# A change to a kernel

A Trainium2 kernel in Tile for eight cores. Each change is traced through the code before it is run; then its result is given, and at the end why.

## The inputs

From the reference program:

~~~python
D_MODEL = 1024
BATCH = 1
SEQ = 1024
DEPTH = 2
GRID_W = 64
CTX_LEN = 256
N_MIXERS = 4
MIX_CONV = 0
MIX_POOL = 1
MIX_MLA = 2
MIX_CHUNK = 3
BRANCH = D_MODEL
EPS = 1e-6
CONV_WIDTH = 31
POOL_WINDOWS = (2, 4, 8, 16)
POOL_GROUP = BRANCH // len(POOL_WINDOWS)
MLA_HEADS = D_MODEL // 128
MLA_NOPE = 128
MLA_ROPE = 64
MLA_V = 128
MLA_Q_RANK = 3 * D_MODEL // 8
MLA_KV_RANK = D_MODEL // 4
MLA_KVC = MLA_KV_RANK + MLA_ROPE
MLA_SCALE = (MLA_NOPE + MLA_ROPE) ** -0.5
ROPE_THETA = 10000.0
Q_BLOCK = 128
CHUNK = 128
CHUNK_GROUPS = 8
CHUNK_GC = BRANCH // CHUNK_GROUPS
kernel_name = 'hybrid_interleaved_diffusion_block'
_drawn_inputs = setup_float32
def setup_float32(seed: int = 0) -> dict:
    key = jax.random.key(0)
    ks = iter(jax.random.split(key, 40))
    def nrm(shape, s):
        return jax.random.normal(next(ks), shape, jnp.float32) * s
    nA, nB, nC, nD = (_n_layers_of(k) for k in range(N_MIXERS))
    D, E = D_MODEL, BRANCH
    HQK = MLA_HEADS * (MLA_NOPE + MLA_ROPE)
    HKV = MLA_HEADS * (MLA_NOPE + MLA_V)
    HV = MLA_HEADS * MLA_V
    return {
        'x': nrm((BATCH, SEQ, D), 1.0),
        'c': nrm((BATCH, D), 1.0),
        'ctx': nrm((BATCH, CTX_LEN, D), 1.0),
        'c_ctx': nrm((D,), 1.0),
        'norm_g': 1.0 + nrm((DEPTH, D), 0.05),
        'w_mod': nrm((DEPTH, D, 3 * D), 0.5 * D ** -0.5),
        'b_mod': nrm((DEPTH, 3 * D), 0.01),
        'cv_w_in': nrm((nA, D, 3 * E), D ** -0.5),
        'cv_dw': nrm((nA, CONV_WIDTH, E), CONV_WIDTH ** -0.5),
        'cv_db': nrm((nA, E), 0.01),
        'cv_ln_g': 1.0 + nrm((nA, E), 0.05),
        'cv_ln_b': nrm((nA, E), 0.01),
        'cv_w_out': nrm((nA, E, D), E ** -0.5),
        'pl_w_in': nrm((nB, D, 2 * E), D ** -0.5),
        'pl_w_grp': nrm((nB, len(POOL_WINDOWS), POOL_GROUP, POOL_GROUP), POOL_GROUP ** -0.5),
        'pl_scale': 1.0 + nrm((nB, E), 0.05),
        'pl_w_out': nrm((nB, E, D), E ** -0.5),
        'ml_w_in': nrm((nC, D, MLA_KVC + MLA_Q_RANK + HV), D ** -0.5),
        'ml_q_norm': 1.0 + nrm((nC, MLA_Q_RANK), 0.05),
        'ml_kv_norm': 1.0 + nrm((nC, MLA_KV_RANK), 0.05),
        'ml_w_uq': nrm((nC, MLA_Q_RANK, HQK), MLA_Q_RANK ** -0.5),
        'ml_w_ukv': nrm((nC, MLA_KV_RANK, HKV), MLA_KV_RANK ** -0.5),
        'ml_nope_norm': 1.0 + nrm((nC, 2, MLA_NOPE), 0.05),
        'ml_rope_norm': 1.0 + nrm((nC, 2, MLA_ROPE), 0.05),
        'ml_w_out': nrm((nC, HV, D), HV ** -0.5),
        'ch_w_in': nrm((nD, D, 3 * E), D ** -0.5),
        'ch_ln_g': 1.0 + nrm((nD, E), 0.05),
        'ch_ln_b': nrm((nD, E), 0.01),
        'ch_w_s': nrm((nD, CHUNK_GROUPS, CHUNK, CHUNK), CHUNK ** -0.5),
        'ch_b_s': 1.0 + nrm((nD, CHUNK, CHUNK_GROUPS), 0.05),
        'ch_w_out': nrm((nD, E, D), E ** -0.5),
    }
def setup_float32(seed=0):
    import zlib
    import numpy as np
    out = dict(_drawn_inputs(seed))
    spreads = {}
    factors = {'norm_g': 3.738,
     'b_mod': 6.801,
     'cv_db': 8.0,
     'cv_ln_g': 8.0,
     'cv_ln_b': 33.185,
     'pl_scale': 6.262}
    for name, (base, spread) in spreads.items():
        noise = np.random.default_rng([zlib.crc32(name.encode()), seed]).standard_normal(out[name].shape)
        drawn = base * np.exp(spread * noise) if base else spread * noise
        out[name] = jnp.asarray(drawn.astype(out[name].dtype))
    for name, factor in factors.items():
        out[name] = (out[name] * factor).astype(out[name].dtype)
    return out
def setup_inputs():
    return {k: jnp.asarray(v).astype(jnp.bfloat16) for k, v in setup_float32(0).items()}
~~~

## The kernel

This version passes the check below.

~~~python
import numpy as np
import ml_dtypes
import concourse.bass as bass
from concourse import mybir
from concourse.libnrt import PhysicalAddress, get_dma_mask_from_physical, logical_to_physical_core_id
BF = mybir.dt.bfloat16
F32 = mybir.dt.float32
ACT = mybir.ActivationFunctionType
ALU = mybir.AluOpType
AX = ("core_a", "core_b", "hbm")
EPS = 1e-6
P = 128
H = 144
def input_shard_spec():
    return {
        "x": (None, AX, None),
        "w_mod": (None, None, AX),
        "b_mod": (None, AX),
        "cv_dw": (None, None, AX),
        "cv_db": (None, AX),
    }
def _consts():
    bf = ml_dtypes.bfloat16
    cm = np.zeros((P, 256), np.float32)
    cm[:, :P] = np.eye(P)
    cm[np.arange(P), P + np.arange(P) % 32] = 1
    L = 1024
    tab = np.zeros((8, P, 544), np.float32)
    for core in range(8):
        t = core * P + np.arange(P)
        for g in range(4):
            h = 1 << g
            tab[core, :, g * P:(g + 1) * P] = 1.0 / (np.minimum(t + h, L) - np.maximum(t - h, 0))
        for w in range(2):
            i = core * P - 8 + 16 * w + np.arange(P)
            tab[core, :, 512 + w] = (i >= 0) & (i < L)
        tab[core, :, 530 + core] = 1
        for i in range(8):
            if core > 0:
                tab[core, (core - 1) * 16 + 8 + i, 514 + i] = 1
            if core < 7:
                tab[core, (core + 1) * 16 + i, 522 + i] = 1
    return cm.astype(bf), tab.reshape(8 * P, 544).astype(bf)
def kernel(tc, ins, outs):
    nc = tc.nc
    out = outs[0]
    cm_np, tab_np = _consts()
    cm_d = nc.inline_tensor(cm_np, name="cmask")
    tab_d = nc.inline_tensor(tab_np, name="ctab")
    G8 = [list(range(8))]
    V, S, T, PL = nc.vector, nc.scalar, nc.tensor, nc.gpsimd
    dma = nc.sync.dma_start
    dma2 = nc.scalar.dma_start
    pools = [tc.tile_pool(name="sb", bufs=1), tc.tile_pool(name="ps", bufs=8, space=bass.MemoryType.PSUM)]
    sb, pp = [p.__enter__() for p in pools]
    def st(shape, dt=BF, name=None, tag=None):
        return sb.tile(shape, dt, name=name, tag=tag or name)
    def ps(dt=F32, name="psb"):
        return pp.tile([P, 512 if dt == F32 else 1024], dt, name=name, tag="ps")
    def after(a, b, sync=False):
        cls = mybir.DependencyClass.Sync if sync else mybir.DependencyClass.NoSync
        tc.add_manual_dep(a.ins, b.ins.name, mybir.DependencyInfo(cls, mybir.DependencyReason.DATA), reason="order")
        return a
    vrc = st([8, P], BF, "vrc")
    vra = st([22, P], BF, "vra")
    cm = st([P, 256], BF, "cm")
    xo = st([P, 1024], BF, "xo")
    wm = [st([P, 8, 384], BF, f"wm{i}") for i in range(2)]
    wmr = [ins["w_mod"][i].rearrange("(k p) n -> p k n", p=P) for i in range(2)]
    dma(out=xo[:], in_=ins["x"][0])
    dma2(out=cm[:], in_=cm_d[:, :])
    dma(out=wm[0][:], in_=wmr[0])
    dma(out=vrc[:], in_=ins["c"][0].rearrange("(k p) -> k p", p=P))
    ident = cm[:, 0:P]
    mask = cm[:, P:P + 32]
    ones = st([P, P], BF, "ones")
    V.memset(ones[:], 1.0)
    onesf = st([P, P], F32, "onesf")
    PL.memset(onesf[:], 1.0)
    nhalf = st([P, 2], F32, "nhalf")
    V.memset(nhalf[:], -0.5)
    warm = st([P, 1], BF, "warm")
    S.activation(warm[:], ones[:, 0:1], ACT.Silu)
    dma(out=vra[0:16, :], in_=ins["norm_g"][:, :].rearrange("a (k p) -> (a k) p", p=P))
    dma(out=vra[16:22, :], in_=ins["b_mod"][:, :].rearrange("a (m p) -> (a m) p", p=P))
    xe = st([16, 1024], BF, "xe")
    pid = nc.sync.partition_id()
    w0 = st([P, 8, 3, P], BF, "w0")
    wi = ins["cv_w_in"][0].rearrange("(k p) n -> p k n", p=P)
    def load_w0(j):
        return dma(out=w0[:, :, j, :], in_=wi[:, :, bass.ds(pid * P + j * 1024, P)])
    load_w0(1)
    dma(out=xe[0:8, :], in_=ins["x"][0, 0:8, :])
    dma(out=xe[8:16, :], in_=ins["x"][0, 120:128, :])
    vrb = st([32, P], BF, "vrb")
    PL.memset(vrb[:], 0.0)
    dwr = st([31, P], BF, "dwr")
    dma(out=dwr[:], in_=ins["cv_dw"][0])
    dma(out=vrb[0:8, :], in_=ins["cv_ln_g"][0].rearrange("(k p) -> k p", p=P))
    dma(out=vrb[8:16, :], in_=ins["cv_ln_b"][0].rearrange("(k p) -> k p", p=P))
    dma(out=vrb[24:25, :], in_=ins["cv_db"][:, :])
    marks = st([P, 16], BF, "marks")
    nmark = [0]
    def mark():
        n = nmark[0]
        nmark[0] += 1
        return after(PL.memset(marks[0:1, n:n + 1], 0.0), cc.last_trigger)
    xg = [st([P, 8, 2, P], BF, f"xg{i}") for i in range(4)]
    modg = [st([P, 8, 3], F32, f"modg{i}") for i in range(2)]
    edg = st([P, 1024], BF, "edg")
    sgr = st([P, 8, H], BF, "sgr")
    yrx = st([P, 8, H + 4], BF, "yrx")
    V.memset(yrx[:], 1.0)
    yr = yrx[:, :, 2:H + 2]
    gtb = st([P, 8, P], BF, "gtb")
    shared = xg + modg + [edg, sgr, yrx, gtb]
    ctx = tc.collective(replica_groups=G8, shared_outs=[t[:] for t in shared], sems=len(shared) + 4)
    cc = ctx.__enter__()
    sem = {id(t): s for t, s in zip(shared, cc.sems)}
    fsem = cc.sems[len(shared):]
    def gather(dst, src, pat):
        inc = cc.remote_dma_broadcast_einops(dst[:], src, remote_sem=sem[id(dst)], repeat=pat)
        cc.wait_inc(sem[id(dst)], inc, acquire=[dst[:]])
        return mark()
    def a2a(dst, src_tile):
        src = src_tile[:]
        src = bass.AP(src.tensor, src.offset, [list(src.ap[0]), [P, 8], [1, H]])
        view = dst[:, :, 2:H + 2] if dst is yrx else dst[:]
        inc = cc.remote_dma_broadcast_einops(view, src, remote_sem=sem[id(dst)],
                                             rearrange="R p S f -> S p R f")
        cc.wait_inc(sem[id(dst)], inc, acquire=[dst[:]])
        return mark()
    def spin(n, src, dep=None, w=512):
        pj = ps(F32, "pj")
        for _ in range(n):
            r = T.matmul(pj[:, 0:w], ident, src, start=True, stop=True)
            if dep is not None:
                after(r, dep)
        return r
    ss2 = st([P, 2], F32, "ss2")
    ssx = st([P, 1], F32, "ssx")
    junk = st([P, 512], BF, "junk")
    junk2 = st([P, 512], BF, "junk2")
    S.activation(junk[:], xo[:, 0:512], ACT.Square, scale=1.0 / 32, accum_out=ss2[:, 0:1])
    V.scalar_tensor_tensor(junk2[:], xo[:, 512:1024], 1.0 / 1024, xo[:, 512:1024], ALU.mult, ALU.mult, accum_out=ss2[:, 1:2])
    rx = st([P, 1], F32, "rx")
    rxo = V.scalar_tensor_tensor(rx[:], ss2[:, 0:1], EPS, ss2[:, 1:2], ALU.add, ALU.add)
    PL.tensor_tensor(rx[:], rx[:], nhalf[:, 0:1], ALU.pow)
    xh = st([P, 1024], BF, "xh")
    xs = st([P, 8, P], BF, "xs")
    xT = st([P, 8, H], BF, "xT")
    tpx = ps(BF, "tpx")
    pch = [None]
    def pc(r):
        if pch[0] is not None:
            after(r, pch[0])
        pch[0] = r
        return r
    def warmup(n, w):
        pj = ps(F32, "pj")
        for _ in range(n):
            pc(T.matmul(pj[:, 0:w], ident, xo[:, 0:w], start=True, stop=True))
    for k in range(8):
        t = T.transpose(tpx[:, k * P:(k + 1) * P], xo[:, k * P:(k + 1) * P], ident)
        if k == 0:
            after(t, rxo, True)
        pc(t)
    warmup(1, 256)
    def prep_x(i):
        c = slice(256 * i, 256 * i + 256)
        V.tensor_scalar(xh[:, c], xo[:, c], rx[:], None, ALU.mult)
        tp = ps(BF, "tp")
        for j in range(2):
            pc(T.transpose(tp[:, j * P:(j + 1) * P], xh[:, (2 * i + j) * P:(2 * i + j + 1) * P], ident))
        return tp
    def send_x(i, tp, dep=None):
        r = (S.copy if i == 1 else V.tensor_copy)(xs[:, 2 * i:2 * i + 2, :].rearrange("p k f -> p (k f)"), tp[:, 0:256])
        if dep is not None:
            after(r, dep, True)
        return gather(xg[i], xs[:, 2 * i:2 * i + 2, :], "R p k f -> S p R k f")
    cp0 = send_x(0, prep_x(0))
    warmup(1, 256)
    tv = ps(BF, "tv")
    pc(T.transpose(tv[:, 0:8], vrc[:, :], ident[0:8, 0:8]))
    vecc = st([P, 8], F32, "vecc")
    V.tensor_copy(vecc[:], tv[:, 0:8])
    tva = ps(BF, "tva")
    pc(T.transpose(tva[:, 0:22], vra[:, :], ident[0:22, 0:22]))
    sc_ = st([P, 8], BF, "silc")
    vec = st([P, 22], F32, "vec")
    V.tensor_copy(vec[:], tva[:, 0:22])
    silc = S.activation(sc_[:], vecc[:], ACT.Silu)
    after(S.copy(xT[:, :, 8:136], tpx[:, :].rearrange("p (k f) -> p k f", k=8)), silc)
    tp1 = prep_x(1)
    tp2 = prep_x(2)
    mods = [st([P, 3], F32, f"mods{i}") for i in range(2)]
    def mod(i, w, dep=None, vdep=None):
        pm = ps(F32, "pm")
        for m in range(3):
            for k in range(8):
                r = T.matmul(pm[:, 32 * m:32 * m + w], wm[i][:, k, m * P:(m + 1) * P], sc_[:, k:k + 1].broadcast_to([P, w]),
                             start=k == 0, stop=k == 7, skip_group_check=True)
                if dep is not None:
                    after(r, dep)
                else:
                    pc(r)
                    if m == 1 and k == 7:
                        pmm1 = r
        if vdep is not None:
            return pm
        m = V.tensor_tensor(mods[i][:], pm[:, 0:96:32], vec[:, 16 + 3 * i:19 + 3 * i], ALU.add)
        gather(modg[i], mods[i][:], "R p m -> S p R m")
        return (r if dep is not None else pmm1), m
    def mod_vec(i, dep=None):
        A = st([P, 8], F32, f"A{i}")
        mg = modg[i][:].rearrange("p r m -> p (r m)")
        a = V.scalar_tensor_tensor(A[:], mg[:, 8:16], 1.0, vec[:, 8 * i:8 + 8 * i], ALU.add, ALU.mult)
        if dep is not None:
            after(a, dep)
        return A, mg[:, 0:8], mg[:, 16:24]
    pmm, modv = mod(0, 24)
    A0, sh0, gt0 = mod_vec(0)
    after(load_w0(0), pmm, True)
    tp3 = prep_x(3)
    send_x(1, tp1, modv)
    send_x(2, tp2, modv)
    cp3 = send_x(3, tp3, modv)
    edgm = gather(edg, xe[:], "R p f -> S (R p) f")
    after(load_w0(2), cp3, True)
    warmup(1, 512)
    pdw = ps(F32, "pdw")
    for p in range(4):
        for j in range(4):
            pc(T.matmul(pdw[32 * p:32 * p + 32, 8 * j:8 * j + 8], dwr[:, 32 * j:32 * j + 32], ident[0:31, p:32:4],
                        start=True, stop=True, tile_position=(0, 32 * p), skip_group_check=True))
    warmup(4, 512)
    lasttp = pch[0]
    after(dma(out=wm[1][:], in_=wmr[1]), cp3, True)
    tab = st([P, 544], BF, "tab")
    vrs = st([1, 1024], BF, "vrs")
    after(dma(out=vrs[:], in_=ins["pl_scale"][:, :]), cp3, True)
    after(dma(out=tab[:], in_=tab_d[bass.ds(pid * P, P), :]), cp3, True)
    sel = tab[:, 514:530]
    wo0 = st([P, 8, 1024], BF, "wo0")
    wo1 = st([P, 8, 1024], BF, "wo1")
    wpl = st([P, 8, 2048], BF, "wpl")
    wgrp = st([P, 4, 2, 256], BF, "wgrp")
    wo0r = ins["cv_w_out"][0].rearrange("(k p) n -> p k n", p=P)
    wo1r = ins["pl_w_out"][0].rearrange("(k p) n -> p k n", p=P)
    wplr = ins["pl_w_in"][0].rearrange("(k p) n -> p k n", p=P)
    for k0, k1 in ((0, 4), (4, 8)):
        after(dma(out=wo0[:, k0:k1, :], in_=wo0r[:, k0:k1, :]), cp3, True)
    sh0b = st([P, 8], BF, "sh0b")
    V.tensor_copy(sh0b[:], sh0)
    w0s = st([P, 3, 8, P], BF, "w0s")
    def scale_w0(j, k0=0, k1=8):
        for k in range(k0, k1):
            w = (PL if j == 2 else V).tensor_scalar(w0s[:, j, k, :], w0[:, k, j, :], A0[:, k:k + 1], None, ALU.mult)
            if j == 2:
                after(w, edgm)
        return w
    bias0 = st([P, 3], F32, "bias0")
    scale_w0(1)
    lasts0 = scale_w0(0)
    pin = [[ps(F32, "pin") for _ in range(2)] for _ in range(2)]
    pl = [lasttp]
    def inproj(j, h, i, kks=(0, 1)):
        for kk in kks:
            k = 2 * i + kk
            pl[0] = after(T.matmul(pin[h][j][:, :], w0s[:, j, k, :], xg[i][:, 4 * h:4 * h + 4, kk, :], start=k == 0, stop=k == 7),
                          pl[0])
        return pl[0]
    pb0 = ps(F32, "pb0")
    def bias_mm(n, j, dep):
        for k in range(8):
            m = T.matmul(pb0[:, n:n + 1], w0[:, k, j, :], sh0b[:, k:k + 1], start=k == 0, stop=k == 7, skip_group_check=True)
            after(m, dep)
        return m
    for h in range(2):
        r = inproj(1, h, 0)
    tvb = ps(BF, "tvb")
    after(T.transpose(tvb[:, 0:32], vrb[:, :], ident[0:32, 0:32]), r)
    pinb = bias_mm(0, 1, r)
    for h in range(2):
        pin0 = inproj(0, h, 0)
    pin1 = bias_mm(2, 0, pin0)
    for j, h, i, kks in ((1, 0, 1, (0, 1)), (0, 0, 1, (0, 1)), (1, 1, 1, (0, 1)), (0, 1, 1, (0, 1)),
                         (1, 0, 2, (0, 1)), (0, 0, 2, (0,)), (1, 0, 3, (0, 1)), (0, 0, 2, (1,)), (0, 0, 3, (0, 1)),
                         (1, 1, 2, (0, 1)), (1, 1, 3, (0, 1)), (0, 1, 2, (0,))):
        lastb1 = inproj(j, h, i, kks)
    V.tensor_scalar(bias0[:, 0:1], pb0[:, 0:1], 0.5, None, ALU.mult)
    V.tensor_copy(bias0[:, 2:3], pb0[:, 2:3])
    vecb = st([P, 32], F32, "vecb")
    V.tensor_copy(vecb[:], tvb[:, 0:32])
    lng, lnb, db = vecb[:, 0:8], vecb[:, 8:16], vecb[:, 24:25]
    dwt = st([P, 4, 8], BF, "dwt")
    S.copy(dwt[:].rearrange("p j q -> p (j q)"), pdw[:, 0:32])
    w4 = st([P, 4, 8, 32], BF, "w4")
    for j in range(4):
        after(V.tensor_tensor(w4[:, j], dwt[:, j, :].unsqueeze(2).broadcast_to([P, 8, 32]),
                              mask.unsqueeze(1).broadcast_to([P, 8, 32]), ALU.mult), lasts0)
    YW = 1024 + 32
    y4 = st([P, 4, YW], BF, "y4")
    PL.memset(y4[:, :, 0:16], 0.0)
    PL.memset(y4[:, :, 1024:YW], 0.0)
    th = st([P, 1024], BF, "th")
    ygp = st([P, 4 + 1024 + 8], BF, "ygp")
    PL.memset(ygp[:, 0:4], 0.0)
    PL.memset(ygp[:, 1028:1036], 0.0)
    sgp = st([P, 1024 + 16], BF, "sgp")
    ycp = st([P, 1024 + 16], BF, "ycp")
    for t in (sgp, ycp):
        PL.memset(t[:, 0:8], 0.0)
        PL.memset(t[:, 1032:1040], 0.0)
    def glu_t(h):
        sl = slice(512 * h, 512 * h + 512)
        return S.activation(th[:, sl], pin[h][1][:, :], ACT.Tanh, scale=0.5, bias=bias0[:, 0:1])
    def glu_p(h):
        sl = slice(512 * h, 512 * h + 512)
        return V.tensor_scalar(th[:, sl], th[:, sl], 1.0, None, ALU.add)
    def glu_d(h, dep):
        sl = slice(512 * h, 512 * h + 512)
        return after(V.scalar_tensor_tensor(ygp[:, 4 + 512 * h:516 + 512 * h], pin[h][0][:, :], bias0[:, 2:3], th[:, sl],
                                            ALU.add, ALU.mult), dep)
    def rep_mm(acc, j, n0, off, n):
        for p in range(4):
            rows = slice(0, P) if n < 512 else slice(32 * j, 32 * j + 32)
            m = T.matmul(acc[32 * p:32 * p + 32, n0:n0 + n], ident[rows, 32 * j:32 * j + 32], ygp[rows, off + p:off + p + n],
                         start=True, stop=True, tile_position=(rows.start, 32 * p), skip_group_check=True)
            after(m, order[0])
        return m
    pgc = {}
    def gmm(h, ks, dep):
        if h not in pgc:
            pgc[h] = ps(F32, "pgc")
        for k in ks:
            m = T.matmul(pgc[h][:, :], w0s[:, 2, k, :], xg[k // 2][:, 4 * h:4 * h + 4, k % 2, :], start=k == 0, stop=k == 7)
            after(m, dep)
        return m
    def gact(h):
        return after(S.activation(sgp[:, 8 + 512 * h:520 + 512 * h], pgc[h][:, :], ACT.Silu, bias=bias0[:, 1:2]), lastcp)
    def evict(h, pys, plan, adep, vdep, mid=None):
        for j in range(4):
            dst = y4[:, j, 12 + 512 * h:524 + 512 * h]
            if plan[j] == "A":
                adep = after(S.copy(dst, pys[j][:, :]), adep)
            else:
                vdep = after(V.tensor_copy(dst, pys[j][:, :]), vdep)
                if mid is not None:
                    vdep, mid = after(mid, vdep), None
        return adep, vdep
    order = [lastb1]
    glu_t(0)
    lastd = glu_d(0, glu_p(0))
    scale_w0(2)
    pys = [ps(F32, "py") for _ in range(4)]
    for j in range(4):
        lastrep = rep_mm(pys[j], j, 0, 1, 512)
    pl[0] = lastrep
    for i, kks in ((2, (1,)), (3, (0, 1))):
        lastab = inproj(0, 1, i, kks)
    bias_mm(1, 2, lastab)
    lasta = glu_t(1)
    lastcp, lastd = evict(0, pys, "AVAV", lasta, lastd, glu_p(1))
    d1 = glu_d(1, lastd)
    order[0] = gmm(0, range(2), lastab)
    for c0, cn in ((0, 480), (480, 272), (752, 272)):
        pc = ps(F32, "pc")
        for q in range(8):
            for j in range(4):
                lastc = T.matmul(pc[32 * j:32 * j + 32, 0:cn], w4[:, j, q, :], y4[:, j, c0 + 4 * q:c0 + 4 * q + cn],
                                 start=q == 0, stop=q == 7, tile_position=(0, 32 * j))
                after(lastc, order[0])
            if c0 == 0 and q == 1:
                order[0] = lastc
                pys = [ps(F32, "py") for _ in range(4)]
                for j in range(4):
                    lastrep = rep_mm(pys[j], j, 0, 513, 512)
                lastcp, lastd = evict(1, pys, "VAVA", lastcp, d1)
                order[0] = lastrep
        if c0 == 0:
            py = ps(F32, "py")
            order[0] = lastc
            for j in range(4):
                order[0] = rep_mm(py, j, 4 * j, 1025, 4)
            lastd = after(V.tensor_copy(y4[:, :, 1036:1040], py[:, 0:16].rearrange("p (j c) -> p j c", j=4)), lastd)
            lastd = after(V.tensor_copy(bias0[:, 1:2], pb0[:, 1:2]), lastd)
        if c0 == 480:
            yev = V.tensor_scalar(ycp[:, 8 + c0:8 + c0 + cn], pc[:, 0:cn], 0.5, db, ALU.mult, ALU.add)
        else:
            S.activation(ycp[:, 8 + c0:8 + c0 + cn], pc[:, 0:cn], ACT.Identity, scale=0.5, bias=db)
    evm = a2a(yrx, ycp)
    gmm(0, range(2, 8), lastc)
    gact(0)
    g1m = gmm(1, range(2), lastc)
    idA, idB = ident, cm[:, 112:128]
    ids = st([P, P], BF, "ids")
    after(V.tensor_scalar(ids[:], ident, 1.0 / 1024, None, ALU.mult), lasts0)
    def diag_of(pq, dst, add):
        V.scalar_tensor_tensor(junk[:, P:H], pq[:, P:H], 1024 * add, ids[:, 112:128], ALU.add, ALU.mult, accum_out=dst[:, 1:2])
        V.scalar_tensor_tensor(junk[:, 0:P], pq[:, 0:P], 1024 * add, ids[:], ALU.add, ALU.mult, accum_out=dst[:, 0:1])
    val = st([P, 2], F32, "val")
    after(V.tensor_copy(val[:], tab[:, 512:514]), yev)
    def spread(col, dt, name, dep=None, vdep=None, adep=None):
        d = st([P, H], dt, name)
        v = V.tensor_scalar(d[:, 0:P], idA, col[:, 0:1], None, ALU.mult)
        if vdep is not None:
            after(v, vdep)
        if adep is None:
            PL.tensor_scalar(d[:, P:H], idB, col[:, 1:2], None, ALU.mult)
        else:
            after(V.tensor_scalar(d[:, P:H], idB, col[:, 1:2], None, ALU.mult), v)
        pb = ps(F32, "pb")
        r = T.matmul(pb[:, 0:H], (ones if dt == BF else onesf)[:], d[:], start=True, stop=True)
        if dep is not None:
            after(r, dep)
        return pb[:, 0:H], r
    pgr = ps(F32, "pgr")
    for r in range(8):
        m = T.matmul(pgr[:, 0:P + 1], yrx[:, r, 2:P + 2], yrx[:, r, 1:P + 2], start=r == 0, stop=r == 7, skip_group_check=True)
        after(m, g1m)
        lastgr = T.matmul(pgr[:, P + 1:H + 2], yrx[:, r, 18:H + 2], yrx[:, r, P + 2:H + 3], start=False, stop=r == 7,
                          skip_group_check=True)
    g1m = gmm(1, range(2, 7), lastgr)
    mu = st([P, 2], F32, "mu")
    m2 = st([P, 2], F32, "m2")
    rs = st([P, 2], F32, "rs")
    V.tensor_scalar(mu[:], pgr[:, 0:H + 2:H + 1], 1.0 / 1024, None, ALU.mult)
    V.scalar_tensor_tensor(m2[:], mu[:], 1.0, mu[:], ALU.mult, ALU.mult)
    diag_of(pgr[:, 1:H + 1], rs, EPS)
    for w in range(2):
        eps = V.tensor_scalar(rs[:, w:w + 1], rs[:, w:w + 1], m2[:, w:w + 1], EPS, ALU.subtract, ALU.max)
    rsp = PL.tensor_tensor(rs[:], rs[:], nhalf[:], ALU.pow)
    pmu, pbm = spread(mu, BF, "dmu", g1m, eps)
    g1m = gmm(1, range(7, 8), pbm)
    mub = st([P, H], BF, "mub")
    mubc = V.tensor_copy(mub[:], pmu)
    u = st([P, 8, H], BF, "u")
    def u_sub(q, E):
        s2 = slice(2 * q, 2 * q + 2)
        return E.tensor_tensor(u[:, s2], yr[:, s2], mub[:].unsqueeze(1).broadcast_to([P, 2, H]), ALU.subtract)
    pm1 = mod(1, 1, g1m, mubc)
    prs, pbr = spread(rs, BF, "drs", None, mubc, yev)
    g1a = gact(1)
    evg = a2a(sgr, sgp)
    after(cc.last_trigger, rsp)
    u_sub(0, V)
    u_sub(1, V)
    after(u_sub(2, PL), evg)
    after(u_sub(3, PL), evg)
    rsb = st([P, H], BF, "rsb")
    rsc = V.tensor_copy(rsb[:], prs)
    ph = ps(F32, "ph")
    for k in range(8):
        m = T.matmul(ph[:, 16 * k:16 * k + 16], edg[:, k * P:(k + 1) * P], sel, start=True, stop=True)
        after(m, pbr)
    plsb = st([P, 1024], BF, "plsb")
    pls = [ps(F32, "pls") for _ in range(2)]
    for hh in range(2):
        m = after(T.matmul(pls[hh][:, :], ones[0:1, :], vrs[:, 512 * hh:512 * hh + 512], start=True, stop=True), m)
    lastsp = spin(2, w0s[:, 0, 0:4, :], m)
    z = st([P, 8, H], BF, "z")
    po = [ps(F32, "po") for _ in range(3)]
    def reg(banks, d, w):
        return banks[d // 3][:, (d % 3) * w:(d % 3 + 1) * w]
    vchain = [rsc]
    achain = [g1a]
    def vc(x):
        vchain[0] = after(x, vchain[0])
        return x
    def ac(x):
        achain[0] = after(x, achain[0])
    def z_mult(q):
        s2 = slice(2 * q, 2 * q + 2)
        if q == 0:
            for k in range(2):
                vc(V.tensor_tensor(u[:, k, :], u[:, k, :], rsb[:], ALU.mult))
        else:
            vc(V.tensor_tensor(u[:, s2], u[:, s2], rsb[:].unsqueeze(1).broadcast_to([P, 2, H]), ALU.mult))
        if q % 2:
            for k in (2 * q, 2 * q + 1):
                if k == 3:
                    z_gate(0, 1)
                vc(V.tensor_scalar(u[:, k, :], u[:, k, :], lng[:, k:k + 1], lnb[:, k:k + 1], ALU.mult, ALU.add))
            ac(S.activation(z[:, s2], u[:, s2], ACT.Silu))
        else:
            for k in (2 * q, 2 * q + 1):
                ac(S.activation(z[:, k, :], u[:, k, :], ACT.Silu, scale=lng[:, k:k + 1], bias=lnb[:, k:k + 1]))
    pok = []
    def z_gate(k0, k1):
        zl = V.tensor_tensor(z[:, k0:k1], z[:, k0:k1], sgr[:, k0:k1], ALU.mult)
        vc(zl)
        kd = [(k, d) for k in range(k0, k1) for d in range(8)]
        if k1 == 8:
            kd = [(k, d) for ds in ((0, 1, 2), (3, 4, 5), (6, 7)) for k in (6, 7) for d in ds]
        for k, d in kd:
            if 1:
                m = T.matmul(reg(po, d, H), wo0[:, k, d * P:(d + 1) * P], z[:, k, :], start=k == 0 and d % 3 == 0, stop=k == 7,
                             skip_group_check=True)
                if pok:
                    after(m, pok[0])
                pok[:] = [m]
        return zl
    z_mult(0)
    vc(V.tensor_tensor(mods[1][:], pm1[:, 0:96:32], vec[:, 19:22], ALU.add))
    gather(modg[1], mods[1][:], "R p m -> S p R m")
    z_mult(1)
    z_gate(1, 2)
    z_mult(2)
    z_gate(2, 4)
    gsel = st([P, 1], F32, "gsel")
    gj = st([P, 8], F32, "gj")
    vc(V.scalar_tensor_tensor(gj[:], modg[1][:].rearrange("p r m -> p (r m)")[:, 16:24], 1.0, tab[:, 530:538],
                              ALU.mult, ALU.mult, accum_out=gsel[:]))
    dgt = st([P, P], BF, "dgt")
    vc(V.tensor_scalar(dgt[:], ident, gsel[:], None, ALU.mult))
    pgt = ps(F32, "pgt")
    after(T.matmul(pgt[:, 0:P], ones[:], dgt[:], start=True, stop=True), pok[0])
    z_mult(3)
    gro = st([P, P], BF, "gro")
    ac(S.copy(gro[:], pgt[:, 0:P]))
    evt = gather(gtb, gro[:], "R p f -> S p R f")
    z_gate(4, 6)
    zl = z_gate(6, 8)
    for h in range(2):
        ac(S.copy(plsb[:, 512 * h:512 * h + 512], pls[h][:, :]))
    A1, sh1, _ = mod_vec(1, zl)
    x1a = st([P, 8, H], BF, "x1a")
    x1n = st([P, 8, P + 4], BF, "x1n")
    after(V.tensor_copy(x1n[:, :, P:P + 1], sh1.unsqueeze(2)), zl)
    ph3 = ph[:, 0:P].rearrange("p (k f) -> p k f", k=8)
    after(V.tensor_copy(xT[:, :, 0:8], ph3[:, :, 0:8]), zl)
    xtc = after(V.tensor_copy(xT[:, :, 136:144], ph3[:, :, 8:16]), zl)
    after(dma(out=wgrp[:], in_=ins["pl_w_grp"][0].rearrange("g (c p) n -> p g c n", p=P)), evm, True)
    for hh, k0, k1, dep in ((0, 0, 1, evm), (0, 1, 2, evm), (0, 2, 3, evm), (0, 3, 4, evg), (0, 4, 8, evg), (1, 0, 1, evg), (1, 1, 4, evt), (1, 4, 6, evt), (1, 6, 8, evt)):
        after(dma(out=wpl[:, k0:k1, 1024 * hh:1024 * hh + 1024], in_=wplr[:, k0:k1, 1024 * hh:1024 * hh + 1024]), dep, True)
    after(dma(out=wo1[:, 4:8, :], in_=wo1r[:, 4:8, :]), evt, True)
    for hh in range(2):
        c5 = slice(512 * hh, 512 * hh + 512)
        after(dma(out=wo1[:, 0:4, c5], in_=wo1r[:, 0:4, c5]), evt, True)
    def wscale(g, E, dep):
        after(E.tensor_tensor(wgrp[:, g], wgrp[:, g], plsb[:, 256 * g:256 * g + 256].unsqueeze(1).broadcast_to([P, 2, 256]),
                              ALU.mult), dep)
    wscale(3, PL, evt)
    wscale(2, PL, evt)
    x1t = st([P, 8, H], BF, "x1t")
    GW = P + 1
    pv = {g: ps(F32, "pv") for g in (1, 3, 2, 0)}
    pr = ps(F32, "pr")
    vch = [pok[0]]
    def vo(m):
        vch[0] = after(m, vch[0])
        return m
    def v_mm(g, ks):
        for k in ks:
            for n in range(2):
                c = 2 * g + n
                lo, hi = 8 - (1 << g), 135 + (1 << g)
                m = T.matmul(pv[g][:, n * H + lo:n * H + hi], wpl[:, k, c * P:(c + 1) * P], x1a[:, k, lo:hi],
                             start=k == 0 and n == 0, stop=k == 7, skip_group_check=True)
                vo(m)
        return m
    for d in range(8):
        V.scalar_tensor_tensor(x1t[:, d, :], reg(po, d, H), gt0[:, d:d + 1], xT[:, d, :], ALU.mult, ALU.add)
        S.activation(x1a[:, d, :], x1t[:, d, :], ACT.Copy, scale=A1[:, d:d + 1])
    def gram1(d):
        x, y = x1t[:, d, 0:P], x1t[:, d, 16:H]
        vo(T.matmul(pr[:, 0:P], x, x, start=d == 0, stop=d == 7, skip_group_check=True))
        vo(T.matmul(pr[:, P:H], y, x1t[:, d, P:H], start=False, stop=d == 7, skip_group_check=True))
    for it in ("0", "1", (1, 0), (3, 0), (2, 0), (0, 0), "2", "3", (1, 1), (3, 1), "4", (2, 1), (0, 1), "5", (1, 2), "6", (3, 2),
               "7", (2, 2), (0, 2)):
        if isinstance(it, str):
            gram1(int(it))
        else:
            v_mm(it[0], (it[1],))
    for g in (1, 3, 2, 0):
        v_mm(g, (3,))
    x1r = st([P, 1024], BF, "x1r")
    r1 = st([P, 2], F32, "r1")
    diag_of(pr, r1, EPS)
    r1m = V.tensor_scalar(r1[:, 1:2], r1[:, 1:2], EPS, None, ALU.max)
    wscale(0, V, r1m)
    wscale(1, V, r1m)
    PL.tensor_tensor(r1[:], r1[:], nhalf[:], ALU.pow)
    dr1 = st([P, H], BF, "dr1")
    V.tensor_scalar(dr1[:, 0:P], idA, r1[:, 0:1], val[:, 0:1], ALU.mult, ALU.mult)
    V.tensor_scalar(dr1[:, P:H], idB, r1[:, 1:2], val[:, 1:2], ALU.mult, ALU.mult)
    v_mm(1, range(4, 8))
    v_mm(3, range(4, 8))
    pb1 = ps(F32, "pb1")
    vo(T.matmul(pb1[:, 0:H], ones[:], dr1[:], start=True, stop=True))
    r1b = st([P, H], BF, "r1b")
    V.tensor_copy(r1b[:], pb1[:, 0:H])
    for g in (2, 0):
        v_mm(g, range(4, 8))
    bias1 = st([P, 8], F32, "bias1")
    sg1 = st([P, 8, P], BF, "sg1")
    vt = st([P, 8, H], BF, "vt")
    vr = st([P, 8, H], BF, "vr")
    s_a = st([P, 8, H], BF, "s_a")
    s_b = st([P, 8, H], BF, "s_b")
    pd = st([P, 8, P], BF, "pd")
    def v_evict(g):
        t2 = slice(2 * g, 2 * g + 2)
        lo, hi = 8 - (1 << g), 135 + (1 << g)
        S.copy(vr[:, t2, lo:hi], pv[g][:, 0:2 * H].rearrange("p (n f) -> p n f", n=2)[:, :, lo:hi])
        V.tensor_tensor(vt[:, t2, lo:hi], vr[:, t2, lo:hi],
                        r1b[:, lo:hi].unsqueeze(1).broadcast_to([P, 2, hi - lo]), ALU.mult)
    def pooled(g):
        t2 = slice(2 * g, 2 * g + 2)
        E = PL if g == 1 else V
        cur, lo, hi, sh = vt, 8 - (1 << g), 135 + (1 << g), 1
        nxt = s_a
        for lev in range(g + 1):
            a = 1 if lev == 0 else sh // 2
            b = 0 if lev == 0 else sh // 2
            lo2, hi2 = lo + a, hi - b
            E.tensor_tensor(nxt[:, t2, lo2:hi2], cur[:, t2, lo2 - a:hi2 - a], cur[:, t2, lo2 + b:hi2 + b], ALU.add)
            cur, nxt = nxt, (s_b if nxt is s_a else s_a)
            lo, hi, sh = lo2, hi2, sh * 2
        E.tensor_tensor(nxt[:, t2, 8:136], cur[:, t2, 8:136],
                        tab[:, g * P:(g + 1) * P].unsqueeze(1).broadcast_to([P, 2, P]), ALU.mult)
        E.tensor_tensor(pd[:, t2], nxt[:, t2, 8:136], vt[:, t2, 8:136], ALU.subtract)
    for hh in range(4):
        s2 = slice(2 * hh, 2 * hh + 2)
        V.tensor_tensor(x1n[:, s2, 0:P], x1a[:, s2, 8:136], r1b[:, 8:136].unsqueeze(1).broadcast_to([P, 2, P]), ALU.mult)
    v_evict(1)
    pooled(1)
    def gate_mm(pq, g, n, dep=None, ks=range(8), solo=True):
        c = 2 * g + n
        for k in ks:
            r = T.matmul(pq[:, n * GW:(n + 1) * GW], wpl[:, k, 1024 + c * P:1024 + (c + 1) * P], x1n[:, k, 0:GW],
                         start=k == 0 and (solo or n == 0), stop=k == 7, skip_group_check=True)
            if dep is not None:
                after(r, dep)
        return r
    def gate_act(pq, g, n0=0, n1=2):
        pq3 = pq[:, 0:2 * GW].rearrange("p (n f) -> p n f", n=2)
        S.copy(bias1[:, 2 * g + n0:2 * g + n1].unsqueeze(2), pq3[:, n0:n1, P:P + 1])
        for n in range(n0, n1):
            c = 2 * g + n
            S.activation(sg1[:, c, :], pq3[:, n, 0:P], ACT.Silu, bias=bias1[:, c:c + 1])
    pqs = [ps(F32, "pq") for _ in range(2)]
    lastq = vch[0]
    for ks in (range(4), range(4, 8)):
        for g in (3, 2):
            for n in range(2):
                lastq = gate_mm(pqs[3 - g], g, n, lastq, ks, False)
            if ks[0]:
                gate_act(pqs[3 - g], g)
    pq = ps(F32, "pq")
    for n in range(2):
        lastq = gate_mm(pq, 1, n, lastq)
    gate_act(pq, 1)
    pq = ps(F32, "pq")
    lastq = gate_mm(pq, 0, 0, lastq)
    pqx = ps(F32, "pq")
    gate_act(pq, 0, 0, 1)
    v_evict(3)
    pooled(3)
    v_evict(2)
    v_evict(0)
    pooled(2)
    pooled(0)
    y1 = st([P, 8, P], BF, "y1")
    def grp(g, dep):
        pw = ps(F32, "pw")
        for n in range(2):
            for c in range(2):
                r = T.matmul(pw[:, n * P:(n + 1) * P], wgrp[:, g, c, n * P:(n + 1) * P], pd[:, 2 * g + c, :],
                             start=c == 0, stop=c == 1, skip_group_check=True)
                after(r, dep)
        for a, b in ((0, 1), (1, 2)) if g == 0 else ((0, 2),):
            t2 = slice(2 * g + a, 2 * g + b)
            V.tensor_tensor(y1[:, t2], pw[:, P * a:P * b].rearrange("p (n f) -> p n f", n=b - a), sg1[:, t2], ALU.mult)
        return r
    lastq = grp(2, grp(3, lastq))
    lastq = gate_mm(pqx, 0, 1, lastq)
    gate_act(pqx, 0, 1, 2)
    lastq = grp(0, grp(1, lastq))
    fs = st([P, 1024], BF, "fs")
    og = st([P, 1024], BF, "og")
    groups = ((0, 1), (2, 3), (4, 5), (6, 7))
    pf = [ps(F32, "pf") for _ in range(4)]
    KA, KB = (6, 7, 4, 5), (2, 3, 0, 1)
    prev = [lastq]
    def out_mm(q, ks):
        c = slice(256 * q, 256 * q + 256)
        for k in ks:
            r = T.matmul(pf[q][:, 0:256], y1[:, k, :], wo1[:, k, c], start=k == 6, stop=k == 1)
            if prev[0] is not None:
                after(r, prev[0])
            prev[0] = r
        if 1 in ks:
            ptr = ps(BF, "ptr")
            for d in (2 * q, 2 * q + 1):
                prev[0] = after(T.transpose(ptr[:, (d % 2) * P:(d % 2 + 1) * P], x1t[:, d, 8:136], ident), prev[0])
            S.copy(x1r[:, c], ptr[:, 0:256])
            o = V.tensor_tensor(og[:, c], pf[q][:, 0:256], gtb[:].rearrange("p r f -> p (r f)")[:, c], ALU.mult)
            if lastf:
                after(o, lastf[-1])
            lastf.append(V.tensor_tensor(fs[:, c], og[:, c], x1r[:, c], ALU.add))
    lastf = []
    out_mm(0, KA + KB)
    out_mm(1, KA + KB)
    out_mm(2, KA + KB)
    out_mm(3, KA + KB)
    orow = out[0].rearrange("(r p) n -> p r n", p=P)
    def slot(q, r0, r1):
        ds = groups[q]
        return xg[min(q, 3)][:, r0:r1, ds[0] % 2:ds[0] % 2 + len(ds)].rearrange("p r k f -> p r (k f)")
    for arm in tc.SwitchCoreId([mybir.EngineType.Pool, mybir.EngineType.SP]):
        me = arm.logical % 8
        base = arm.logical - me
        def phys(r):
            return logical_to_physical_core_id(base + r, arm.node_id_4, trn_type="TRN2")
        masks = [get_dma_mask_from_physical(phys(r), phys(0)) for r in range(8)]
        pa = PhysicalAddress.from_phys(phys(0), node_id=arm.node_id_4)
        for q, ds in enumerate(groups):
            c = slice(P * ds[0], P * (ds[-1] + 1))
            if me:
                cc.remote_dma(slot(q, me, me + 1)[:, 0], fs[:, c], remote_sem=fsem[q],
                              pid=pa.pnc, routing_id=pa.rid, dma_engine_mask=masks[me])
            else:
                cc.wait_inc(fsem[q], sum(bin(m).count("1") for m in masks[1:]), acquire=[slot(q, 0, 8)])
        if not me:
            def own(c):
                dma(out=out[0, 0:P, c], in_=fs[:, c])
            def others(q):
                ds = groups[q]
                dma(out=orow[:, 1:8, P * ds[0]:P * (ds[-1] + 1)], in_=slot(q, 1, 8))
            own(slice(0, 512))
            others(0)
            others(1)
            own(slice(512, 1024))
            others(2)
            others(3)
    ctx.__exit__(None, None, None)
    for p in reversed(pools):
        p.__exit__(None, None, None)
~~~

## The check

Each version is built for the chip and then run in the instruction-level simulator with its race detector on. The run must end, and the outputs must be finite and agree with the reference within bounds. A version can fail by a data race, a semaphore race, a deadlock, NaN or inf, wrong values, a read of memory that it has not written, or a refusal by the build. The simulator fills memory that was never written with NaN and refuses most reads of bytes that still belong to an earlier tile. Tile gives a tile its slot at its first write; tiles of one tag take their slots in the order in which the code first writes them, while other ready work may be reordered; a deadlock over slots is found when the kernel is built. The race detector takes semaphore waits and drains, with what follows from them, as order. Queue order serves between TensorE's matmuls and transposes, except in the row-tile case below; on another engine it does not order a compute instruction's write after an earlier compute instruction's read, whatever the distance. It also counts as data races, when nothing orders them, two engines on one PSUM bank and 32-partition quadrant, reads included; two matmuls from different row tiles of one tiling mode into one bank and quadrant; and two Pool instructions in which different Q7 cores both read or both write the same 16 partitions, the cores being counted from each operand's start partition. A wait on an engine's compute instruction covers its earlier compute instructions. Most reads of SBUF or PSUM bytes last written under another tensor's name are refused, padding included.

## Change 1, to the kernel above

~~~diff
--- before.py
+++ after.py
@@ -87,8 +87,8 @@
     pid = nc.sync.partition_id()
     w0 = st([P, 8, 3, P], BF, "w0")
     wi = ins["cv_w_in"][0].rearrange("(k p) n -> p k n", p=P)
-    def load_w0(j):
-        return dma(out=w0[:, :, j, :], in_=wi[:, :, bass.ds(pid * P + j * 1024, P)])
+    def load_w0(j, k0=0, k1=8):
+        return dma(out=w0[:, k0:k1, j, :], in_=wi[:, k0:k1, bass.ds(pid * P + j * 1024, P)])
     load_w0(1)
     dma(out=xe[0:8, :], in_=ins["x"][0, 0:8, :])
     dma(out=xe[8:16, :], in_=ins["x"][0, 120:128, :])
@@ -220,12 +220,12 @@
         return A, mg[:, 0:8], mg[:, 16:24]
     pmm, modv = mod(0, 24)
     A0, sh0, gt0 = mod_vec(0)
-    after(load_w0(0), pmm, True)
+    after(load_w0(0, 0, 4), pmm, True)
     tp3 = prep_x(3)
     send_x(1, tp1, modv)
     send_x(2, tp2, modv)
     cp3 = send_x(3, tp3, modv)
-    edgm = gather(edg, xe[:], "R p f -> S (R p) f")
+    after(load_w0(0, 4, 8), cp3, True)
     after(load_w0(2), cp3, True)
     warmup(1, 512)
     pdw = ps(F32, "pdw")
@@ -233,7 +233,7 @@
         for j in range(4):
             pc(T.matmul(pdw[32 * p:32 * p + 32, 8 * j:8 * j + 8], dwr[:, 32 * j:32 * j + 32], ident[0:31, p:32:4],
                         start=True, stop=True, tile_position=(0, 32 * p), skip_group_check=True))
-    warmup(4, 512)
+    warmup(2, 512)
     lasttp = pch[0]
     after(dma(out=wm[1][:], in_=wmr[1]), cp3, True)
     tab = st([P, 544], BF, "tab")
@@ -261,7 +261,7 @@
         return w
     bias0 = st([P, 3], F32, "bias0")
     scale_w0(1)
-    lasts0 = scale_w0(0)
+    lasts0 = scale_w0(0, 0, 4)
     pin = [[ps(F32, "pin") for _ in range(2)] for _ in range(2)]
     pl = [lasttp]
     def inproj(j, h, i, kks=(0, 1)):
@@ -283,13 +283,12 @@
     pinb = bias_mm(0, 1, r)
     for h in range(2):
         pin0 = inproj(0, h, 0)
-    pin1 = bias_mm(2, 0, pin0)
-    for j, h, i, kks in ((1, 0, 1, (0, 1)), (0, 0, 1, (0, 1)), (1, 1, 1, (0, 1)), (0, 1, 1, (0, 1)),
-                         (1, 0, 2, (0, 1)), (0, 0, 2, (0,)), (1, 0, 3, (0, 1)), (0, 0, 2, (1,)), (0, 0, 3, (0, 1)),
-                         (1, 1, 2, (0, 1)), (1, 1, 3, (0, 1)), (0, 1, 2, (0,))):
-        lastb1 = inproj(j, h, i, kks)
+    for j, h, i in ((1, 0, 1), (1, 1, 1), (0, 0, 1), (0, 1, 1), (1, 0, 2), (1, 1, 2), (1, 0, 3), (1, 1, 3)):
+        lastb1 = inproj(j, h, i)
+    pl[0] = bias_mm(2, 0, lastb1)
+    for j, h, i in ((0, 0, 2), (0, 0, 3), (0, 1, 2)):
+        lastb1 = inproj(j, h, i)
     V.tensor_scalar(bias0[:, 0:1], pb0[:, 0:1], 0.5, None, ALU.mult)
-    V.tensor_copy(bias0[:, 2:3], pb0[:, 2:3])
     vecb = st([P, 32], F32, "vecb")
     V.tensor_copy(vecb[:], tvb[:, 0:32])
     lng, lnb, db = vecb[:, 0:8], vecb[:, 8:16], vecb[:, 24:25]
@@ -297,8 +296,13 @@
     S.copy(dwt[:].rearrange("p j q -> p (j q)"), pdw[:, 0:32])
     w4 = st([P, 4, 8, 32], BF, "w4")
     for j in range(4):
-        after(V.tensor_tensor(w4[:, j], dwt[:, j, :].unsqueeze(2).broadcast_to([P, 8, 32]),
-                              mask.unsqueeze(1).broadcast_to([P, 8, 32]), ALU.mult), lasts0)
+        w4l = after(V.tensor_tensor(w4[:, j], dwt[:, j, :].unsqueeze(2).broadcast_to([P, 8, 32]),
+                                    mask.unsqueeze(1).broadcast_to([P, 8, 32]), ALU.mult), lasts0)
+    edgm = gather(edg, xe[:], "R p f -> S (R p) f")
+    after(cc.last_trigger, w4l, True)
+    ba = V.tensor_copy(bias0[:, 2:3], pb0[:, 2:3])
+    for k in range(4, 8):
+        after(scale_w0(0, k, k + 1), w4l)
     YW = 1024 + 32
     y4 = st([P, 4, YW], BF, "y4")
     PL.memset(y4[:, :, 0:16], 0.0)
@@ -339,53 +343,54 @@
         return m
     def gact(h):
         return after(S.activation(sgp[:, 8 + 512 * h:520 + 512 * h], pgc[h][:, :], ACT.Silu, bias=bias0[:, 1:2]), lastcp)
-    def evict(h, pys, plan, adep, vdep, mid=None):
-        for j in range(4):
-            dst = y4[:, j, 12 + 512 * h:524 + 512 * h]
-            if plan[j] == "A":
-                adep = after(S.copy(dst, pys[j][:, :]), adep)
+    def evict(h, pys, plan, adep, vdep):
+        for e, j, a, b in plan:
+            dst = y4[:, j, 12 + 512 * h + a:12 + 512 * h + b]
+            if e == "A":
+                adep = after(S.copy(dst, pys[j][:, a:b]), adep)
             else:
-                vdep = after(V.tensor_copy(dst, pys[j][:, :]), vdep)
-                if mid is not None:
-                    vdep, mid = after(mid, vdep), None
+                vdep = after(V.tensor_copy(dst, pys[j][:, a:b]), vdep)
         return adep, vdep
     order = [lastb1]
     glu_t(0)
-    lastd = glu_d(0, glu_p(0))
+    lasta = glu_t(1)
+    t0 = glu_p(0)
+    lastd = glu_d(0, after(glu_p(1), t0))
     scale_w0(2)
     pys = [ps(F32, "py") for _ in range(4)]
     for j in range(4):
         lastrep = rep_mm(pys[j], j, 0, 1, 512)
     pl[0] = lastrep
-    for i, kks in ((2, (1,)), (3, (0, 1))):
-        lastab = inproj(0, 1, i, kks)
+    lastab = inproj(0, 1, 3)
     bias_mm(1, 2, lastab)
-    lasta = glu_t(1)
-    lastcp, lastd = evict(0, pys, "AVAV", lasta, lastd, glu_p(1))
+    lo = [("A", 0, 0, 268), ("V", 1, 0, 268), ("A", 2, 0, 268), ("V", 3, 0, 268)]
+    hi = [(e, j, 268, 512) for e, j, _, _ in lo]
+    lastcp, lastd = evict(0, pys, lo, lasta, lastd)
     d1 = glu_d(1, lastd)
+    lastcp, lastd = evict(0, pys, hi, lastcp, d1)
     order[0] = gmm(0, range(2), lastab)
-    for c0, cn in ((0, 480), (480, 272), (752, 272)):
+    for c0, cn in ((0, 240), (240, 240), (480, 272), (752, 272)):
         pc = ps(F32, "pc")
         for q in range(8):
             for j in range(4):
                 lastc = T.matmul(pc[32 * j:32 * j + 32, 0:cn], w4[:, j, q, :], y4[:, j, c0 + 4 * q:c0 + 4 * q + cn],
                                  start=q == 0, stop=q == 7, tile_position=(0, 32 * j))
                 after(lastc, order[0])
-            if c0 == 0 and q == 1:
-                order[0] = lastc
-                pys = [ps(F32, "py") for _ in range(4)]
-                for j in range(4):
-                    lastrep = rep_mm(pys[j], j, 0, 513, 512)
-                lastcp, lastd = evict(1, pys, "VAVA", lastcp, d1)
-                order[0] = lastrep
         if c0 == 0:
+            order[0] = lastc
+            pys = [ps(F32, "py") for _ in range(4)]
+            for j in range(4):
+                lastrep = rep_mm(pys[j], j, 0, 513, 512)
+            lastcp, lastd = evict(1, pys, [("V", 0, 0, 512), ("A", 1, 0, 512), ("V", 2, 0, 512), ("A", 3, 0, 512)], lastcp, lastd)
+            order[0] = lastrep
+        if c0 == 240:
             py = ps(F32, "py")
             order[0] = lastc
             for j in range(4):
                 order[0] = rep_mm(py, j, 4 * j, 1025, 4)
             lastd = after(V.tensor_copy(y4[:, :, 1036:1040], py[:, 0:16].rearrange("p (j c) -> p j c", j=4)), lastd)
             lastd = after(V.tensor_copy(bias0[:, 1:2], pb0[:, 1:2]), lastd)
-        if c0 == 480:
+        if c0 in (240, 480):
             yev = V.tensor_scalar(ycp[:, 8 + c0:8 + c0 + cn], pc[:, 0:cn], 0.5, db, ALU.mult, ALU.add)
         else:
             S.activation(ycp[:, 8 + c0:8 + c0 + cn], pc[:, 0:cn], ACT.Identity, scale=0.5, bias=db)
~~~

### Trace

1. Hunks in order.
- `load_w0` gains `k0, k1` and slices `w0` and `wi` alike.
- The j=0 load splits: k 0..3 after `pmm`, k 4..7 after `cp3`. The `edg` gather leaves this place.
- `warmup(4, 512)` becomes `warmup(2, 512)`, one `pj` bank.
- `lasts0 = scale_w0(0, 0, 4)` fills only w0s[:, 0, 0..3].
- The `inproj` list is reordered, with `bias_mm(2, 0, ...)` moved inside it. The copy of pb0 column 2 moves later.
- After the `w4` loop come the `edg` gather (trigger after `w4l`), `ba`, and the scaling of w0s[:, 0, 4..7].
- `evict` takes a column plan. `glu_t(1)` and `glu_p(1)` move earlier, and `inproj(0, 1, 2)` is now whole.
- The first convolution block of 480 columns becomes 240 + 240. The second replication comes after the first 240. `yev` also covers c0 = 240.

2. Load split. The call with k0=0, k1=4 writes w0[:, 0:4, 0, :] from wi[:, 0:4, ...]; the second writes w0[:, 4:8, 0, :]. Both shapes are [128, 4, 128] on both sides. Together they fill all of j=0 once. Both stand in the code before `bias_mm(2, 0, ...)`, the first reader of raw k 4..7. The Trainium skill's DMA page says completion needs the full semaphore count; Tile places that wait on the recorded write. The load itself closes.

3. Is `w0s` filled before each read? The writers in code order are:
- `scale_w0(1)`: w0s[:, 1, 0..7].
- `lasts0 = scale_w0(0, 0, 4)`: with `for k in range(k0, k1)`, k = 0, 1, 2, 3, so w0s[:, 0, 0..3].

The readers follow: `T.matmul(pin[h][j][:, :], w0s[:, j, k, :], ...)` with `k = 2 * i + kk`.
- `inproj(0, h, 0)`: k = 0, 1. Written.
- (1, 0, 1) and (1, 1, 1): j=1, k = 2, 3. Written.
- (0, 0, 1) and (0, 1, 1): j=0, k = 2, 3. Written.
- (1, h, 2) and (1, h, 3): j=1, k = 4..7. Written.
- (0, 0, 2): j=0, k = 4, 5. No writer so far.
- (0, 0, 3): j=0, k = 6, 7. No writer so far.
- (0, 1, 2): j=0, k = 4, 5. No writer so far.

4. Could a writer stand somewhere before these calls? The only line naming w0s[:, 0, 4..7] as output is reached through `for k in range(4, 8): after(scale_w0(0, k, k + 1), w4l)`. It stands after the `w4` loop, the gather and `ba`, all of which follow the `inproj` loop. The calls run in Python order, and dependencies are recorded per instruction as it is traced. At the trace of the matmul (0, 0, 2), kk = 0, the access history of w0s[:, 0, 4, :] holds no write.

The later scale is therefore recorded as a write after an earlier read, and the matmul goes first. The sole explicit edge on the scale is to `w4l`; none makes a matmul wait for it.

5. What bytes lie there? `w0s` is `st([P, 3, 8, P], BF, "w0s")`, its own tag in a pool with bufs=1. No memset covers it and no earlier tile of that tag exists. The 128 columns of each of k = 4..7 at j=0 were never written, so they hold the simulator's NaN fill. The matmuls read them as the stationary operand and would put NaN in pin[0][0] and pin[1][0], then into `ygp` and `y4`. The first event is the read of unwritten memory on the TensorE queue, certain on every core.

6. Does `inproj(0, 1, 3)`, after `lastrep`, fare better? It reads k = 6, 7 after the late scaling in the code, so that one is ordered. It accumulates onto a bank already fed by (0, 1, 2), which was not.

7. Bias columns. `bias_mm(0, 1, r)`, then `bias_mm(2, 0, lastb1)`, then `bias_mm(1, 2, lastab)` share bank pb0. Each opening matmul clears the accumulate bits but leaves data, by the Trainium skill's PSUM page. Each column's eight trips end before the next group starts along the `inproj` chain. `ba` reads column 2 and is traced after its eighth trip and before column 1 is written. It precedes both `glu_d` calls, which read `bias0[:, 2:3]`. This closes.

8. Gather move. `after(cc.last_trigger, w4l, True)` makes the send wait for VectorE. `w4l` needs `dwt` (from pdw) and `lasts0`, which need modg[0] and the first loads, not `edg`. `scale_w0(2)`, whose instructions take `after(w, edgm)`, is called after `edgm` is assigned. The first readers of `edg`, the `ph` matmuls, come much later. No cycle appears.

9. PSUM slots. At the first `pys`, the live banks are four pin, pb0 and possibly pdw and tvb. `glu_t(0)` and `glu_d(0)` free pin[0][1] and pin[0][0]; pdw and tvb go with `dwt` and `vecb`. That leaves pin[1][0], pin[1][1] and pb0: three, plus four py is seven. `glu_d(0)` now stands behind `glu_p(1)`, hence `glu_t(1)`, which needs pin[1][1]. That bank is complete at (1, 1, 3), before `lastb1`, so nothing there waits for a py slot. In the c0 = 0 block, pgc, pb0, pc and four new py make seven once the first four are evicted.

10. Convolution columns. c0 = 0, cn = 240: the last tap reads y4 up to 28 + 240 = 268. The `lo` plan writes 12..280, which covers it. `hi` writes 280..524. c0 = 240 reads 240..508, inside 524. c0 = 480 reads up to 480 + 28 + 272 = 780, after the h=1 eviction wrote 524..1036. c0 = 752 ends at 1052, inside 1056, with 1036..1040 from the small copy and the rest memset. Outputs 0..240, 240..480, 480..752 and 752..1024 tile `ycp` once.

11. The h=0 evictions split each bank by columns but keep one engine per bank: ScalarE on j = 0, 2 and VectorE on 1, 3. No two engines meet in a bank there.

12. Weighing. The orders, slots and column ranges hold. One fault stands and is deterministic: the matmuls of (0, 0, 2), (0, 0, 3) and (0, 1, 2) are traced before the lines that write w0s[:, 0, 4..7], so they read bytes nothing wrote. NaN in the outputs would only be its consequence. The forecast is a failure by a read of never-written memory.

Verdict before the run: it reads memory that it has not written, or goes out of bounds (chance of passing: 3 in 100).

### Result

The version read memory that it had not written, or went out of bounds.

~~~text
concourse.bass_interp.WorkerFailure: Worker process crashed during simulation: 1 (exit code 1), 2 (exit code 1), 3 (exit code 1), 4 (exit code 1), 5 (exit code 1), 6 (exit code 1), 7 (exit code 1), 8 (exit code 1)
Worker 1 raised RuntimeError: Attempt to read data for sbuf tensor w0s_288 (id: 51) accessed memory that's uninitialized
(The other workers' errors are in this exception's `raised`, and on stderr.)
~~~

## Trying a fix

Step 3 found this fault: the message's w0s_288 is `w0s`, whose slices at j=0, k = 4..7 are read by `inproj` calls (0, 0, 2), (0, 0, 3) and (0, 1, 2) before their late scaling. Those calls have to follow the `scale_w0(0, k, k + 1)` loop.

~~~diff
--- before.py
+++ after.py
@@ -287,6 +287,4 @@
         lastb1 = inproj(j, h, i)
     pl[0] = bias_mm(2, 0, lastb1)
-    for j, h, i in ((0, 0, 2), (0, 0, 3), (0, 1, 2)):
-        lastb1 = inproj(j, h, i)
     V.tensor_scalar(bias0[:, 0:1], pb0[:, 0:1], 0.5, None, ALU.mult)
     vecb = st([P, 32], F32, "vecb")
@@ -304,4 +302,6 @@
     for k in range(4, 8):
         after(scale_w0(0, k, k + 1), w4l)
+    for j, h, i in ((0, 0, 2), (0, 0, 3), (0, 1, 2)):
+        lastb1 = inproj(j, h, i)
     YW = 1024 + 32
     y4 = st([P, 4, YW], BF, "y4")
~~~

Every k of j=0 is now written before a matmul names it, and `pl[0]` still hangs these calls behind `bias_mm(2, 0, lastb1)`. The scales need `w4l`, which waits for no moved matmul, so no cycle arises. No PSUM tile is first written between the two places, so slot order stays. What remains is a second fault hidden in the edge gather or the split convolution; their orders and column ranges hold on recount. Chance of passing: 86 in 100.

The patched version passed the check.

The run confirms the fault: with the three `inproj` calls behind the scaling loop, the read of unwritten `w0s` is gone and the check passes; the version was not run on a chip. The patch cures the fault by restoring the producer edges, and gives up no part of the change. Moving the scaling loop with its `dwt` and `w4` lines ahead of the three calls would be another place.

## Why change 1 failed

Tile records dependencies in the order in which the code issues instructions, so a producer written later counts as a write after a read, and the reader never waits for it. Before the change, `lasts0 = scale_w0(0)` filled all eight slices of j = 0 ahead of every `inproj` call; the change left only the first four there.

A chip would be harmed too (not run): these matmuls would take whatever SBUF held as scaled `cv_w_in` weights, and the scaled values would arrive later.

The trace in hindsight. The forecast was right, by the real cause. Steps 3 and 4 decided it, and they hold.

Step 7 is false in "Each column's eight trips end before the next group starts along the `inproj` chain": `pinb = bias_mm(0, 1, r)` is never put into `pl[0]`, so that chain does not hold column 0's end. Columns 2 and 1 are chained. The patched version keeps those lines and passed. Step 9 counts one bank too many in "That leaves pin[1][0], pin[1][1] and pb0: three": `glu_t(1)` is the last reader of pin[1][1] and runs before `glu_d(0)`, so that bank is free too; the overcount is harmless. Its pass also supports the slot, column and eviction claims of steps 9 to 11, for the simulator only. It leaves the gather where the change put it, so the pass supports step 8 as well.

To carry over. When a change splits a producer loop and moves its second part later, list every reader's index range and check that each part is issued in the code before its first reader; a dependency tracker turns a late producer into a write after a read.
